# A change to a kernel

A Trainium2 kernel in Tile for eight cores. Each change is traced through the code before it is run; then its result is given, and at the end why.

## The inputs

From the reference program:

~~~python
D_MODEL = 1024
BATCH = 1
SEQ = 512
DEPTH = 1
D_MIX = D_MODEL
D_ATTN = D_MIX // 2
D_LRU = D_MIX - D_ATTN
HEAD_DIM = 64
N_ATTN_HEADS = D_ATTN // HEAD_DIM
N_LRU_BLOCKS = 8
LRU_BLOCK = D_LRU // N_LRU_BLOCKS
CONV_WIDTH = 4
RG_C = 8.0
MOBA_BLOCK = 256
MOBA_TOPK = 3
Q_CHUNK = 32
D_IN = 4 * D_ATTN + 2 * D_LRU
EPS = 1e-6
kernel_name = "hybrid_moba_rglru_adaln"
_drawn_inputs = setup_float32
def setup_float32(seed: int = 0) -> dict:
    key = jax.random.key(0)
    ks = jax.random.split(key, 20)
    f32 = jnp.float32
    L = DEPTH
    nrm = lambda k, shape, s: jax.random.normal(k, shape, f32) * s
    u = jax.random.uniform(ks[13], (L, D_LRU), f32, 0.9, 0.999)
    a0 = u ** (1.0 / RG_C)
    return {
        "x": jax.random.normal(ks[0], (BATCH, SEQ, D_MODEL), f32),
        "c": jax.random.normal(ks[1], (BATCH, D_MODEL), f32),
        "norm_w": 1.0 + nrm(ks[2], (L, D_MODEL), 0.05),
        "ada_w": nrm(ks[3], (L, D_MODEL, 3 * D_MODEL), D_MODEL ** -0.5),
        "ada_b": nrm(ks[4], (L, 3 * D_MODEL), 0.01),
        "w_in": nrm(ks[5], (L, D_MODEL, D_IN), D_MODEL ** -0.5),
        "conv_w": nrm(ks[6], (L, CONV_WIDTH, D_LRU), CONV_WIDTH ** -0.5),
        "conv_b": nrm(ks[7], (L, D_LRU), 0.01),
        "rg_a_w": nrm(ks[8], (L, N_LRU_BLOCKS, LRU_BLOCK, LRU_BLOCK), LRU_BLOCK ** -0.5),
        "rg_a_b": nrm(ks[9], (L, D_LRU), 0.01),
        "rg_x_w": nrm(ks[10], (L, N_LRU_BLOCKS, LRU_BLOCK, LRU_BLOCK), LRU_BLOCK ** -0.5),
        "rg_x_b": nrm(ks[11], (L, D_LRU), 0.01),
        "rg_lambda": jnp.log(a0) - jnp.log1p(-a0),
        "attn_out_norm_w": 1.0 + nrm(ks[14], (L, D_ATTN), 0.05),
        "lru_out_norm_w": 1.0 + nrm(ks[15], (L, D_LRU), 0.05),
        "w_out": nrm(ks[16], (L, D_MIX, D_MODEL), D_MIX ** -0.5),
        "final_norm_w": 1.0 + nrm(ks[17], (D_MODEL,), 0.05),
    }
def setup_float32(seed=0):
    import zlib
    import numpy as np
    out = dict(_drawn_inputs(seed))
    spreads = {}
    factors = {'ada_b': 4.631,
     'conv_b': 8.0,
     'rg_a_b': 59.939,
     'rg_x_b': 23.333,
     'attn_out_norm_w': 3.379,
     'lru_out_norm_w': 3.894}
    for name, (base, spread) in spreads.items():
        noise = np.random.default_rng([zlib.crc32(name.encode()), seed]).standard_normal(out[name].shape)
        drawn = base * np.exp(spread * noise) if base else spread * noise
        out[name] = __import__('jax').numpy.asarray(drawn.astype(out[name].dtype))
    for name, factor in factors.items():
        out[name] = (out[name] * factor).astype(out[name].dtype)
    return out
def setup_inputs():
    return {k: jnp.asarray(v).astype(jnp.bfloat16) for k, v in setup_float32(0).items()}
~~~

## The kernel

This version passes the check below. Lines that stand in the diff are not repeated here, as marked.

~~~python
# ... lines 1 to 5 stand in the diff
AF = mybir.ActivationFunctionType
BF = mybir.dt.bfloat16
F32 = mybir.dt.float32
AX = mybir.AxisListType
R8 = ("core_a", "core_b", "hbm")
# ... lines 11 to 16 stand in the diff
        "c": (None, R8),
        "ada_w": (None, R8, None),
        "conv_w": (None, None, R8),
        "conv_b": (None, R8),
        "rg_a_w": (None, R8, None, None),
        "rg_x_w": (None, R8, None, None),
        "rg_a_b": (None, R8),
        "rg_x_b": (None, R8),
        "rg_lambda": (None, R8),
# ... lines 26 to 40 stand in the diff
    aug = []
    for h in range(8):
        s = 2.0 ** -(h + 1)
# ... lines 44 to 115 stand in the diff
        xssb = st([128, 1], BF, "xssb")
        xssl = st([128, 1], BF, "xssl")
# ... lines 118 to 162 stand in the diff
        V.tensor_scalar_mul(lA[:], rg[:], cv[:, 41:42])
        gbp = ps.tile([128, 2], F32, name="gbp", tag="b5")
        for g in range(2):
            for h in range(2):
                T.matmul(gbp[64 * h:64 * h + 64, g:g + 1], lhsT=rg[0:64, 64 * g:64 * g + 64], rhs=cvb[0:64, :],
# ... lines 168 to 331 stand in the diff
        rz = st([128, 1], F32, "rz")
        S.activation(rz[:], zsp[:], AF.Ln, scale=1.0 / 1024, bias=eps[:])
        S.activation(rz[:], rz[:], AF.Exp, scale=-0.5)
        of = st([128, 512], BF, "of")
        V.tensor_scalar_mul(of[:, 0:256], op[:, 0:256], rz[:])
        S.activation(of[:, 256:512], op[:, 256:512], AF.Copy, scale=rz[:])
        og = st([128, 8, 512], BF, "og")
        with tc.collective(replica_groups=G, shared_outs=[og[:]], sems=1) as cc:
            i1 = cc.remote_dma_broadcast_einops(og[:], of[:], remote_sem=cc.sems[0], repeat="R p f -> S p R f")
            cc.wait_inc(cc.sems[0], i1, acquire=[og[:]])
        ov = out[0].rearrange("(r t) (h f) -> h t r f", r=8, h=2)
        for h in range(2):
            nc.sync.dma_start(out=ov[h], in_=og[64 * h:64 * h + 64, :, :])
~~~

## The check

Each version is built for the chip and then run in the instruction-level simulator with its race detector on. The run must end, and the outputs must be finite and agree with the reference within bounds. A version can fail by a data race, a semaphore race, a deadlock, NaN or inf, wrong values, a read of memory that it has not written, or a refusal by the build. The simulator fills memory that was never written with NaN and refuses most reads of bytes that still belong to an earlier tile. Tile gives a tile its slot at its first write; tiles of one tag take their slots in the order in which the code first writes them, while other ready work may be reordered; a deadlock over slots is found when the kernel is built.

## Change 1, to the kernel above

~~~diff
--- before.py
+++ after.py
@@ -1,5 +1,6 @@
 import numpy as np
 import ml_dtypes
+from contextlib import ExitStack
 from concourse import mybir
 import concourse.bass as bass
 AL = mybir.AluOpType
@@ -11,6 +12,8 @@
 G = [list(range(8))]
 NEG = -1.0e30
 EPS = 1e-6
+LNEXP = "natural_log_exp_and_others"
+SIGT = "sigmoid_and_others"
 def input_shard_spec():
     return {
         "x": (None, R8, None),
@@ -26,15 +29,7 @@
         "attn_out_norm_w": (None, R8),
         "lru_out_norm_w": (None, R8),
     }
-def _tables():
-    bf = ml_dtypes.bfloat16
-    i = np.arange(128)
-    ident = np.eye(128, dtype=np.float32)
-    mq = np.where(i[:, None] >= i[None, :], 0.0, NEG)
-    mk = mq.T
-    bones = ((i[:, None] // 64) == (i[None, :] // 64)).astype(np.float32)
-    pair = ((i[:, None] // 2) == (i[None, :] // 2)).astype(np.float32)
-    consts = np.concatenate([ident, mq, mk, bones, pair], axis=1).astype(bf)
+def _alibi_rows():
     pos = np.arange(512)
     hi, lo = (pos // 256) * 256.0, pos % 256.0
     one = np.ones(512)
@@ -44,72 +39,83 @@
         q = np.stack([one, one, -s * hi, -s * lo])
         k = np.stack([s * hi, s * lo, one, one])
         aug.append(np.stack([q, k], axis=1))
-    return consts, np.stack(aug).astype(bf)
+    return np.stack(aug).astype(ml_dtypes.bfloat16)
 def kernel(tc, ins, outs):
     nc = tc.nc
     V, S, P, T = nc.vector, nc.scalar, nc.gpsimd, nc.tensor
     out = outs[0]
-    consts_np, aug_np = _tables()
-    consts_d = nc.inline_tensor(consts_np, name="ctab")
-    aug_d = nc.inline_tensor(aug_np, name="augtab")
-    from contextlib import ExitStack
+    aug_d = nc.inline_tensor(_alibi_rows(), name="augtab")
     with ExitStack() as es:
         sb = es.enter_context(tc.sbuf_pool(name="sb", bufs=1))
         ps = es.enter_context(tc.psum_pool(name="ps", bufs=1))
+        pid_s = nc.sync.partition_id()
+        pid_a = S.partition_id()
+        es.enter_context(tc.manual_schedule())
         def st(shape, dt, name):
             return sb.tile(shape, dt, name=name)
-        pid = S.partition_id()
         xs = st([128, 512], BF, "xs")
-        nc.sync.dma_start(out=xs[:], in_=ins["x"][0].rearrange("t (h f) -> (t h) f", h=2))
         aw = st([128, 3072], BF, "aw")
-        nc.sync.dma_start(out=aw[:, 0:2048], in_=ins["ada_w"][0][:, 0:2048])
-        cst = st([128, 640], BF, "cst")
-        P.dma_start(out=cst[:], in_=consts_d[:, :])
-        cc_ = st([128, 1], BF, "ccol")
-        S.dma_start(out=cc_[:], in_=ins["c"][0].rearrange("(p o) -> p o", o=1))
+        ccol = st([128, 1], BF, "ccol")
         wi = st([128, 6, 8, 64], BF, "wi")
-        wv = ins["w_in"][0].rearrange("(k p) (s h d) -> s h p k d", p=128, s=6, h=8)
-        for s_ in (4, 2, 0, 1, 3, 5):
-            S.dma_start(out=wi[:, s_], in_=wv[s_][bass.ds(pid, 1)][0])
-        nc.sync.dma_start(out=aw[:, 2048:3072], in_=ins["ada_w"][0][:, 2048:3072])
-        ident, mq, mk = cst[:, 0:128], cst[:, 128:256], cst[:, 256:384]
-        bones, pair = cst[:, 384:512], cst[:, 512:640]
         qT = st([68, 512], BF, "qT")
         kT = st([68, 512], BF, "kT")
-        S.dma_start(out=qT[64:68, :], in_=aug_d[bass.ds(pid, 1), :, 0, :][0])
-        S.dma_start(out=kT[64:68, :], in_=aug_d[bass.ds(pid, 1), :, 1, :][0])
         sv = st([64, 128], BF, "sv")
-        V.memset(sv[:], 0.0)
-        P.dma_start(out=sv[0:24, :], in_=ins["ada_b"][0].rearrange("(g p) -> g p", p=128))
-        P.dma_start(out=sv[24:32, :], in_=ins["norm_w"][0].rearrange("(g p) -> g p", p=128))
-        P.dma_start(out=sv[32:40, :], in_=ins["final_norm_w"].rearrange("(g p) -> g p", p=128))
-        P.dma_start(out=sv[40:42, :], in_=ins["conv_w"][0].rearrange("(a b) d -> a (b d)", a=2))
-        for i, n in enumerate(["conv_b", "rg_a_b", "rg_x_b", "rg_lambda"]):
-            nc.sync.dma_start(out=sv[42 + i:43 + i, :].rearrange("o (r d) -> o r d", r=2),
-                              in_=ins[n][0:1, :].unsqueeze(1).to_broadcast([1, 2, 64]))
-        nc.sync.dma_start(out=sv[46:47, 0:64], in_=ins["attn_out_norm_w"][0:1, :])
-        nc.sync.dma_start(out=sv[46:47, 64:128], in_=ins["lru_out_norm_w"][0:1, :])
         rg = st([128, 192], BF, "rg")
-        for h in range(2):
-            P.dma_start(out=rg[64 * h:64 * h + 64, 0:64], in_=ins["rg_a_w"][0, 0])
-            P.dma_start(out=rg[64 * h:64 * h + 64, 64:128], in_=ins["rg_x_w"][0, 0])
         wo = st([128, 8, 1024], BF, "wo")
-        for h in range(2):
-            for q in range(2):
+        ident = st([128, 128], BF, "ident")
+        mq = st([128, 128], BF, "mq")
+        mk = st([128, 128], BF, "mk")
+        bones = st([128, 128], BF, "bones")
+        pair = st([128, 128], BF, "pair")
+        onesb = st([128, 128], BF, "onesb")
+        wz = st([128, 512], BF, "wz")
+        wv = ins["w_in"][0].rearrange("(k p) (s h d) -> s h p k d", p=128, s=6, h=8)
+        def load_wi(s):
+            nc.sync.dma_start(out=wi[:, s], in_=wv[s][bass.ds(pid_s, 1)][0])
+        nc.sync.dma_start(out=xs[:], in_=ins["x"][0].rearrange("t (h f) -> (t h) f", h=2))
+        nc.sync.dma_start(out=aw[:, 0:1024], in_=ins["ada_w"][0][:, 0:1024])
+        nc.sync.dma_start(out=aw[:, 1024:2048], in_=ins["ada_w"][0][:, 1024:2048])
+        for s in (4, 0, 1, 5, 3, 2):
+            load_wi(s)
+        nc.sync.dma_start(out=aw[:, 2048:3072], in_=ins["ada_w"][0][:, 2048:3072])
+        for q in range(2):
+            for h in range(2):
                 nc.sync.dma_start(
                     out=wo[64 * h:64 * h + 64, 4 * q:4 * q + 4, :],
                     in_=ins["w_out"][0][512 * h + 256 * q:512 * h + 256 * q + 256, :].rearrange("(r d) c -> d r c", d=64))
-        t1 = st([128, 1], F32, "t1")
-        S.activation(t1[:], cc_[:], AF.Exp, scale=-1.0)
-        V.tensor_scalar_add(t1[:], t1[:], 1.0)
-        V.reciprocal(t1[:], t1[:])
-        sc = st([128, 1], BF, "sc")
-        V.tensor_mul(sc[:], t1[:], cc_[:])
-        mps = ps.tile([128, 64], F32, name="mps", tag="b0")
-        for g in range(24):
-            T.matmul(mps[:, g:g + 1], lhsT=aw[:, 128 * g:128 * g + 128], rhs=sc[:], start=True, stop=True)
-        m1 = st([128, 24], F32, "m1")
-        V.tensor_copy(m1[:], mps[:, 0:24])
+        S.dma_start(out=ccol[:], in_=ins["c"][0].rearrange("(p o) -> p o", o=1))
+        S.dma_start(out=sv[0:24, :], in_=ins["ada_b"][0].rearrange("(g p) -> g p", p=128))
+        S.dma_start(out=sv[24:32, :], in_=ins["norm_w"][0].rearrange("(g p) -> g p", p=128))
+        S.preload_act_table_set(LNEXP)
+        V.memset(wz[:], 0.0)
+        V.memset(onesb[:], 1.0)
+        P.memset(ident[:], 0.0)
+        P.affine_select(ident[:], ident[:], pattern=[[-1, 128]], compare_op=AL.not_equal, fill=1.0, base=0, channel_multiplier=1)
+        P.affine_select(pair[:].rearrange("p (c e) -> p c e", e=2), onesb[:].rearrange("p (c e) -> p c e", e=2),
+                        pattern=[[-2, 64], [0, 2]], compare_op=AL.is_ge, fill=0.0, base=0, channel_multiplier=1)
+        P.affine_select(pair[:].rearrange("p (c e) -> p c e", e=2), pair[:].rearrange("p (c e) -> p c e", e=2),
+                        pattern=[[2, 64], [0, 2]], compare_op=AL.is_ge, fill=0.0, base=1, channel_multiplier=-1)
+        for t, n in ((0, "rg_a_w"), (1, "rg_x_w")):
+            for h in range(2):
+                P.dma_start(out=rg[64 * h:64 * h + 64, 64 * t:64 * t + 64], in_=ins[n][0, 0])
+        eps = st([128, 1], F32, "eps")
+        V.memset(eps[:], EPS)
+        tiny = st([128, 1], F32, "tiny")
+        V.memset(tiny[:], 2.0 ** -60)
+        lnh = st([128, 1], F32, "lnh")
+        V.memset(lnh[:], float(0.5 * np.log(2.0)))
+        x2 = st([128, 516], BF, "x2")
+        V.memset(x2[:, 0:4], 0.0)
+        V.memset(bones[:], 0.0)
+        V.memset(bones[0:64, 0:64], 1.0)
+        V.memset(bones[64:128, 64:128], 1.0)
+        vn = st([128, 4, 65], BF, "vn")
+        V.memset(vn[:, :, 64:65], 1.0)
+        wps = ps.tile([128, 512], F32, name="wps", tag="b0")
+        def warm(n, cols=512):
+            for _ in range(n):
+                T.matmul(wps[:, 0:cols], lhsT=wz[:, 0:128], rhs=wz[:, 0:cols], start=True, stop=True)
+        warm(7)
         sq = st([128, 512], BF, "sq")
         xss = st([128, 1], F32, "xss")
         S.activation(sq[:], xs[:], AF.Square, accum_out=xss[:])
@@ -118,45 +124,83 @@
         V.tensor_copy(xssb[:], xss[:])
         V.tensor_sub(xssl[:], xss[:], xssb[:])
         sps = ps.tile([128, 1], F32, name="sps", tag="b1")
-        T.matmul(sps[:], lhsT=pair, rhs=xssb[:], start=True, stop=False)
-        T.matmul(sps[:], lhsT=pair, rhs=xssl[:], start=False, stop=True)
-        eps = st([128, 1], F32, "eps")
-        V.memset(eps[:], EPS)
-        lnh = st([128, 1], F32, "lnh")
-        V.memset(lnh[:], float(np.log(0.5)))
+        T.matmul(sps[:], lhsT=pair[:], rhs=xssb[:], start=True, stop=False)
+        T.matmul(sps[:], lhsT=pair[:], rhs=xssl[:], start=False, stop=True)
+        t1 = st([128, 1], F32, "t1")
+        S.activation(t1[:], ccol[:], AF.Exp, scale=-1.0)
         rx = st([128, 1], F32, "rx")
         S.activation(rx[:], sps[:], AF.Ln, scale=1.0 / 1024, bias=eps[:])
         S.activation(rx[:], rx[:], AF.Exp, scale=-0.5)
+        V.tensor_scalar_add(t1[:], t1[:], 1.0)
+        V.reciprocal(t1[:], t1[:])
+        sc = st([128, 1], BF, "sc")
+        V.tensor_mul(sc[:], t1[:], ccol[:])
         xh = st([128, 512], BF, "xh")
         V.tensor_scalar_mul(xh[:], xs[:], rx[:])
         xtp = ps.tile([128, 4, 64, 2], BF, name="xtp", tag="b2")
         for q in range(4):
-            T.transpose(xtp[:, q].rearrange("p t h -> p (t h)"), xh[:, 128 * q:128 * q + 128], ident)
+            T.transpose(xtp[:, q].rearrange("p t h -> p (t h)"), xh[:, 128 * q:128 * q + 128], ident[:])
         xht = st([128, 2, 4, 64], BF, "xht")
+        V.tensor_copy(xht[:, 0], xtp[:, :, :, 0])
+        S.copy(xht[:, 1], xtp[:, :, :, 1])
+        mps = ps.tile([128, 64], F32, name="mps", tag="b3")
+        for g in range(16):
+            T.matmul(mps[:, g:g + 1], lhsT=aw[:, 128 * g:128 * g + 128], rhs=sc[:], start=True, stop=True)
+        m1 = st([128, 16], F32, "m1")
+        V.tensor_copy(m1[:], mps[:, 0:16])
+        e1 = st([128, 8, 16], F32, "e1")
+        xg = [st([128, 8, 256], BF, f"xg{i}") for i in range(2)]
+        with tc.collective(replica_groups=G, shared_outs=[e1[:], xg[0][:], xg[1][:]], sems=3) as cc:
+            i2 = [cc.remote_dma_broadcast_einops(xg[0][:], xht[:, 0].rearrange("p q t -> p (q t)"),
+                                                 remote_sem=cc.sems[1], repeat="R p f -> S p R f")]
+            i1 = cc.remote_dma_broadcast_einops(e1[:], m1[:], remote_sem=cc.sems[0], repeat="R p f -> S p R f")
+            i2.append(cc.remote_dma_broadcast_einops(xg[1][:], xht[:, 1].rearrange("p q t -> p (q t)"),
+                                                     remote_sem=cc.sems[2], repeat="R p f -> S p R f"))
+            cc.wait_inc(cc.sems[0], i1, acquire=[e1[:]])
+            for i in range(2):
+                cc.wait_inc(cc.sems[1 + i], i2[i], acquire=[xg[i][:]])
+        S.dma_start(out=qT[64:68, :], in_=aug_d[bass.ds(pid_a, 1), :, 0, :][0])
+        S.dma_start(out=kT[64:68, :], in_=aug_d[bass.ds(pid_a, 1), :, 1, :][0])
+        P.dma_start(out=sv[40:42, :], in_=ins["conv_w"][0].rearrange("(a b) d -> a (b d)", a=2))
+        for i, n in enumerate(["conv_b", "rg_a_b", "rg_x_b", "rg_lambda"]):
+            P.dma_start(out=sv[42 + i:43 + i, :].rearrange("o (r d) -> o r d", r=2),
+                        in_=ins[n][0:1, :].unsqueeze(1).to_broadcast([1, 2, 64]))
+        svp = ps.tile([128, 32], BF, name="svp", tag="b4")
+        T.transpose(svp[:], sv[0:32, :], ident[0:32, 0:32])
+        cv = st([128, 64], F32, "cv")
+        V.tensor_copy(cv[:, 0:32], svp[:])
+        warm(8)
+        md = st([128, 24], F32, "md")
+        V.tensor_reduce(md[:, 0:16], e1[:].rearrange("p r g -> p g r"), axis=AX.X, op=AL.add)
+        V.tensor_add(md[:, 0:16], md[:, 0:16], cv[:, 0:16])
+        sca = st([128, 8], F32, "sca")
+        V.scalar_tensor_tensor(sca[:], md[:, 8:16], 1.0, cv[:, 24:32], op0=AL.add, op1=AL.mult)
+        hT = [st([128, 512], BF, f"hT{k}") for k in range(8)]
+        for k in (0, 1, 2, 3, 4, 5, 6, 7):
+            o = hT[k][:].rearrange("p (r t) -> p r t", r=8)
+            i_ = xg[k // 4][:].rearrange("p r (k t) -> p r k t", k=4)[:, :, k % 4]
+            if k in (2, 5, 7):
+                S.activation(o, i_, AF.Identity, scale=sca[:, k:k + 1], bias=md[:, k:k + 1])
+            else:
+                V.tensor_scalar(o, i_, sca[:, k:k + 1], md[:, k:k + 1], op0=AL.mult, op1=AL.add)
+        P.dma_start(out=sv[32:40, :], in_=ins["final_norm_w"].rearrange("(g p) -> g p", p=128))
+        P.dma_start(out=sv[46:47, 0:64], in_=ins["attn_out_norm_w"][0:1, :])
+        P.dma_start(out=sv[46:47, 64:128], in_=ins["lru_out_norm_w"][0:1, :])
+        V.memset(mq[:], 0.0)
+        P.affine_select(mq[:], mq[:], pattern=[[-1, 128]], compare_op=AL.is_ge, fill=NEG, base=0, channel_multiplier=1)
+        V.memset(mk[:], 0.0)
+        P.affine_select(mk[:], mk[:], pattern=[[1, 128]], compare_op=AL.is_ge, fill=NEG, base=0, channel_multiplier=-1)
+        pl = ps.tile([128, 512], F32, name="pl", tag="b1")
+        for k in range(8):
+            for i in range(2):
+                T.matmul(pl[64 * i:64 * i + 64, :], lhsT=wi[:, 4, k, :], rhs=hT[k][:], start=(k == 0), stop=(k == 7))
+        svq = ps.tile([128, 32], BF, name="svq", tag="b4")
+        T.transpose(svq[:, 0:15], sv[32:47, :], ident[32:47, 32:47])
+        V.tensor_copy(cv[:, 32:47], svq[:, 0:15])
+        cvb = st([128, 1], BF, "cvb")
+        V.tensor_copy(cvb[:], svq[:, 10:11])
         for h in range(2):
-            V.tensor_copy(xht[:, h], xtp[:, :, :, h])
-        xrp = ps.tile([128, 4, 64, 2], BF, name="xrp", tag="b3")
-        for q in range(4):
-            T.transpose(xrp[:, q].rearrange("p t h -> p (t h)"), xs[:, 128 * q:128 * q + 128], ident)
-        xrt = st([128, 2, 4, 64], BF, "xrt")
-        for h in range(2):
-            S.copy(xrt[:, h], xrp[:, :, :, h])
-        e1 = st([128, 8, 24], F32, "e1")
-        xg = st([128, 8, 512], BF, "xg")
-        with tc.collective(replica_groups=G, shared_outs=[e1[:], xg[:]], sems=2) as cc:
-            i1 = cc.remote_dma_broadcast_einops(e1[:], m1[:], remote_sem=cc.sems[0], repeat="R p f -> S p R f")
-            i2 = cc.remote_dma_broadcast_einops(xg[:], xht[:].rearrange("p h q t -> p (h q t)"),
-                                                remote_sem=cc.sems[1], repeat="R p f -> S p R f")
-            cc.wait_inc(cc.sems[0], i1, acquire=[e1[:]])
-            cc.wait_inc(cc.sems[1], i2, acquire=[xg[:]])
-        svp = ps.tile([128, 64], BF, name="svp", tag="b4")
-        T.transpose(svp[:], sv[:], ident[0:64, 0:64])
-        cv = st([128, 64], F32, "cv")
-        V.tensor_copy(cv[:], svp[:])
-        cvb = st([128, 1], BF, "cvb")
-        V.tensor_copy(cvb[:], svp[:, 42:43])
-        for h in range(2):
-            V.tensor_copy(rg[64 * h:64 * h + 64, 128:192], cst[64 * h:64 * h + 64, 64 * h:64 * h + 64])
+            P.tensor_copy(rg[64 * h:64 * h + 64, 128:192], ident[64 * h:64 * h + 64, 64 * h:64 * h + 64])
         lB = st([128, 192], BF, "lB")
         lA = st([128, 192], BF, "lA")
         V.tensor_scalar_mul(lB[:], rg[:], cv[:, 40:41])
@@ -168,164 +212,173 @@
                          start=True, stop=True)
         gb = st([128, 2], F32, "gb")
         V.tensor_add(gb[:], gbp[:], cv[:, 43:45])
-        V.tensor_scalar_mul(gb[:], gb[:], 0.5)
         ab = st([128, 1], F32, "ab")
         S.activation(ab[:], cv[:, 45:46], AF.Abs)
         S.activation(ab[:], ab[:], AF.Exp, scale=-1.0)
         S.activation(ab[:], ab[:], AF.Ln, bias=1.0)
+        S.preload_act_table_set(SIGT)
         mn = st([128, 1], F32, "mn")
         V.tensor_scalar(mn[:], cv[:, 45:46], -1.0, 0.0, op0=AL.mult, op1=AL.max)
         V.tensor_add(mn[:], mn[:], ab[:])
-        p4 = st([128, 1], F32, "p4")
-        n4 = st([128, 1], F32, "n4")
-        V.tensor_scalar_mul(p4[:], mn[:], 4.0)
-        V.tensor_scalar_mul(n4[:], mn[:], -4.0)
-        nwh = st([128, 1], F32, "nwh")
-        V.tensor_scalar_mul(nwh[:], cv[:, 46:47], 0.5)
+        p8 = st([128, 1], F32, "p8")
+        n8 = st([128, 1], F32, "n8")
+        V.tensor_scalar_mul(p8[:], mn[:], 8.0)
+        V.tensor_scalar_mul(n8[:], mn[:], -8.0)
         dgf = st([128, 8, 128], BF, "dgf")
         for m in range(8):
-            P.tensor_scalar_mul(dgf[:, m], ident, cv[:, 32 + m:33 + m])
-        onesb = st([128, 128], BF, "onesb")
-        V.memset(onesb[:], 1.0)
-        md = st([128, 24], F32, "md")
-        V.tensor_reduce(md[:], e1[:].rearrange("p r g -> p g r"), axis=AX.X, op=AL.add)
-        V.tensor_add(md[:], md[:], cv[:, 0:24])
-        sca = st([128, 8], F32, "sca")
-        V.tensor_scalar_add(sca[:], md[:, 8:16], 1.0)
-        V.tensor_mul(sca[:], sca[:], cv[:, 24:32])
-        hT = st([128, 8, 512], BF, "hT")
-        xgv = xg[:].rearrange("p r (k t) -> p r k t", k=8)
+            P.tensor_scalar(dgf[:, m], ident[:], cv[:, 32 + m:33 + m], 1.0, op0=AL.mult, op1=AL.mult)
+        V.tensor_copy(x2[0:64, 4:516], pl[0:64, :])
+        S.copy(x2[64:128, 3:515], pl[64:128, :])
+        pq = ps.tile([128, 512], F32, name="pq", tag="b2")
         for k in range(8):
-            o = hT[:, k].rearrange("p (r t) -> p r t", r=8)
-            if k % 3 == 2:
-                S.activation(o, xgv[:, :, k], AF.Identity, scale=sca[:, k:k + 1], bias=md[:, k:k + 1])
-            else:
-                V.tensor_scalar(o, xgv[:, :, k], sca[:, k:k + 1], md[:, k:k + 1], op0=AL.mult, op1=AL.add)
-        def proj(tag, s0, s1):
-            p = ps.tile([128, 512], F32, name="pj" + tag, tag=tag)
-            for i, s in enumerate((s0, s1)):
-                for k in range(8):
-                    T.matmul(p[64 * i:64 * i + 64, :], lhsT=wi[:, s, k, :], rhs=hT[:, k], start=(k == 0), stop=(k == 7))
-            return p
-        pl = proj("b6", 2, 4)
-        pq = proj("b7", 0, 1)
-        pz = proj("b5", 3, 5)
-        x2 = st([128, 516], BF, "x2")
-        V.memset(x2[:, 0:4], 0.0)
-        V.tensor_copy(x2[0:64, 4:516], pl[64:128, :])
-        S.copy(x2[64:128, 3:515], pl[64:128, :])
-        vT = st([64, 512], BF, "vT")
-        V.tensor_copy(vT[:], pl[0:64, :])
-        S.mul(qT[0:64, :], pq[0:64, :], 0.125)
-        S.copy(kT[0:64, :], pq[64:128, :])
-        gp = ps.tile([128, 2, 256], F32, name="gp", tag="b0")
-        xcp = ps.tile([128, 256], F32, name="xcp", tag="b1")
+            for i in range(2):
+                T.matmul(pq[64 * i:64 * i + 64, :], lhsT=wi[:, i, k, :], rhs=hT[k][:], start=(k == 0), stop=(k == 7))
+        gp = ps.tile([128, 2, 256], F32, name="gp", tag="b5")
+        xcp = ps.tile([128, 256], F32, name="xcp", tag="b6")
         for g in range(3):
             for h in range(2):
                 dst = (gp[64 * h:64 * h + 64, g, :] if g < 2 else xcp[64 * h:64 * h + 64, :])
                 T.matmul(dst, lhsT=lA[:, 64 * g:64 * g + 64], rhs=x2[:, 256 * h + 3:256 * h + 259], start=True, stop=False)
                 T.matmul(dst, lhsT=lB[:, 64 * g:64 * g + 64], rhs=x2[:, 256 * h + 1:256 * h + 257], start=False, stop=True)
-        thr = st([128, 256], F32, "thr")
-        thi = st([128, 256], F32, "thi")
-        S.activation(thr[:], gp[:, 0], AF.Tanh, scale=0.5, bias=gb[:, 0:1])
-        S.activation(thi[:], gp[:, 1], AF.Tanh, scale=0.5, bias=gb[:, 1:2])
-        xc = st([128, 256], F32, "xc")
-        V.tensor_scalar_add(xc[:], xcp[:], cv[:, 42:43])
+        sgr = st([128, 256], F32, "sgr")
+        sgi = st([128, 256], F32, "sgi")
+        S.activation(sgr[:], gp[:, 0], AF.Sigmoid, bias=gb[:, 0:1])
+        tn = st([128, 256], F32, "tn")
+        S.activation(tn[:], sgr[:], AF.Tanh, scale=p8[:])
+        S.activation(sgi[:], gp[:, 1], AF.Sigmoid, bias=gb[:, 1:2])
+        ix = st([128, 256], F32, "ix")
+        V.scalar_tensor_tensor(ix[:], xcp[:], cv[:, 42:43], sgi[:], op0=AL.add, op1=AL.mult)
+        V.tensor_scalar_mul(qT[0:64, :], pq[0:64, :], 0.125)
+        S.copy(kT[0:64, :], pq[64:128, :])
+        pz = ps.tile([128, 512], F32, name="pz", tag="b3")
+        for k in range(8):
+            for i in range(2):
+                T.matmul(pz[64 * i:64 * i + 64, :], lhsT=wi[:, 3 + 2 * i, k, :], rhs=hT[k][:], start=(k == 0), stop=(k == 7))
+        sz = st([128, 512], BF, "sz")
+        S.activation(sz[:], pz[:], AF.Sigmoid)
+        S.preload_act_table_set(LNEXP)
+        gz = st([128, 512], BF, "gz")
+        nm = st([128, 4], F32, "nm")
+        dg = st([128, 4, 128], BF, "dg")
+        pt = st([128, 4, 4, 128], BF, "pt")
+        stags = {3: "b7", 2: "b1", 1: "b7", 0: "b1"}
+        ttags = {3: "b2", 2: "b4", 1: "b2", 0: "b4"}
+        sps_, tps_ = {}, {}
+        def scores(i):
+            sp = sps_[i] = ps.tile([128, 512], F32, name=f"sp{i}", tag=stags[i])
+            n = 128 * (i + 1)
+            T.matmul(sp[:, 0:n], lhsT=qT[:, 128 * i:128 * i + 128], rhs=kT[:, 0:n], start=True, stop=False)
+            T.matmul(sp[:, n - 128:n], lhsT=ident[:], rhs=mq[:], start=False, stop=True)
+            V.tensor_reduce(nm[:, i:i + 1], sp[:, 0:n], axis=AX.X, op=AL.max, negate=True)
+            V.tensor_scalar_mul(dg[:, i], ident[:], nm[:, i:i + 1])
+        def scoresT(i):
+            tp = tps_[i] = ps.tile([128, 4, 128], F32, name=f"tp{i}", tag=ttags[i])
+            for j in range(i + 1):
+                T.matmul(tp[:, j], lhsT=kT[:, 128 * j:128 * j + 128], rhs=qT[:, 128 * i:128 * i + 128], start=True, stop=False)
+                if j == i:
+                    T.matmul(tp[:, j], lhsT=ident[:], rhs=mk[:], start=False, stop=False)
+                T.matmul(tp[:, j], lhsT=onesb[:], rhs=dg[:, i], start=False, stop=True)
+            S.activation(pt[:, i, 0:i + 1], tp[:, 0:i + 1], AF.Exp)
+        scores(3)
+        l1 = st([128, 256], F32, "l1")
+        l2 = st([128, 256], F32, "l2")
+        S.activation(l1[:], tn[:], AF.Ln, bias=tiny[:])
+        S.activation(l2[:], tn[:], AF.Ln, bias=1.0)
+        V.tensor_sub(l1[:], l1[:], l2[:])
         la = st([128, 256], F32, "la")
-        S.activation(la[:], thr[:], AF.Exp, scale=n4[:], bias=n4[:])
-        tn = st([128, 256], F32, "tn")
-        S.activation(tn[:], thr[:], AF.Tanh, scale=p4[:], bias=p4[:])
-        thz = st([128, 512], BF, "thz")
-        S.activation(thz[:], pz[:], AF.Tanh, scale=0.5)
-        zs = st([128, 512], BF, "zs")
-        S.activation(zs[:], pz[:], AF.Copy, scale=nwh[:])
-        gz = st([128, 512], BF, "gz")
-        V.scalar_tensor_tensor(gz[:], thz[:], 1.0, zs[:], op0=AL.add, op1=AL.mult)
-        a2 = st([128, 256], F32, "a2")
-        P.tensor_mul(a2[:], la[:], la[:])
-        w = st([128, 256], F32, "w")
-        V.scalar_tensor_tensor(w[:], a2[:], 1.0, tn[:], op0=AL.add, op1=AL.mult)
-        V.tensor_scalar_max(w[:], w[:], 2.0 ** -60)
-        S.activation(w[:], w[:], AF.Ln)
-        S.activation(w[:], w[:], AF.Exp, scale=0.5, bias=lnh[:])
-        ix = st([128, 256], F32, "ix")
-        V.scalar_tensor_tensor(ix[:], thi[:], 1.0, xc[:], op0=AL.add, op1=AL.mult)
+        S.activation(la[:], sgr[:], AF.Exp, scale=n8[:])
+        S.activation(l1[:], l1[:], AF.Exp, scale=0.5, bias=lnh[:])
+        scores(2)
+        vp = ps.tile([128, 4, 64], F32, name="vp", tag="b0")
+        for j in range(4):
+            for k in range(8):
+                T.matmul(vp[:, j], lhsT=hT[k][:, 128 * j:128 * j + 128], rhs=wi[:, 2, k, :], start=(k == 0), stop=(k == 7))
+        scoresT(3)
         bb = st([128, 256], F32, "bb")
-        V.tensor_mul(bb[:], w[:], ix[:])
+        V.tensor_mul(bb[:], l1[:], ix[:])
         hh = st([128, 256], F32, "hh")
         V.tensor_tensor_scan(hh[0:64, :], la[0:64, :], bb[0:64, :], 0.0, op0=AL.mult, op1=AL.add)
         h0 = st([128, 1], F32, "h0")
+        scores(1)
+        V.tensor_copy(vn[:, :, 0:64], vp[:])
+        scoresT(2)
+        scores(0)
+        scoresT(1)
+        scoresT(0)
         V.tensor_copy(h0[64:128, :], hh[0:64, 255:256])
         V.tensor_tensor_scan(hh[64:128, :], la[64:128, :], bb[64:128, :], h0[64:128, :], op0=AL.mult, op1=AL.add)
-        vtp = ps.tile([128, 4, 64], BF, name="vtp", tag="b4")
-        for j in range(4):
-            T.transpose(vtp[:, j], vT[:, 128 * j:128 * j + 128], ident[0:64, 0:64])
-        vn = st([128, 4, 128], BF, "vn")
-        V.memset(vn[:, :, 64:128], 1.0)
-        V.tensor_copy(vn[:, :, 0:64], vtp[:])
-        pv = ps.tile([128, 512], F32, name="pv", tag="b6")
-        nm = st([128, 4], F32, "nm")
-        dg = st([128, 4, 128], BF, "dg")
-        pt = st([128, 4, 4, 128], BF, "pt")
-        stags = {3: "b2", 2: "b3", 1: "b2", 0: "b3"}
-        ttags = {3: "b7", 2: "b5", 1: "b7", 0: "b5"}
+        V.tensor_mul(gz[:], pz[:], sz[:])
+        pv = ps.tile([128, 4, 65], F32, name="pv", tag="b6")
         for i in (3, 2, 1, 0):
-            sp = ps.tile([128, 512], F32, name=f"sp{i}", tag=stags[i])
-            n = 128 * (i + 1)
-            T.matmul(sp[:, 0:n], lhsT=qT[:, 128 * i:128 * i + 128], rhs=kT[:, 0:n], start=True, stop=False)
-            T.matmul(sp[:, n - 128:n], lhsT=ident, rhs=mq, start=False, stop=True)
-            V.tensor_reduce(nm[:, i:i + 1], sp[:, 0:n], axis=AX.X, op=AL.max, negate=True)
-            V.tensor_scalar_mul(dg[:, i], ident, nm[:, i:i + 1])
-            tp = ps.tile([128, 4, 128], F32, name=f"tp{i}", tag=ttags[i])
             for j in range(i + 1):
-                T.matmul(tp[:, j], lhsT=kT[:, 128 * j:128 * j + 128], rhs=qT[:, 128 * i:128 * i + 128], start=True, stop=False)
-                if j == i:
-                    T.matmul(tp[:, j], lhsT=ident, rhs=mk, start=False, stop=False)
-                T.matmul(tp[:, j], lhsT=onesb[:], rhs=dg[:, i], start=False, stop=True)
-            S.activation(pt[:, i, 0:i + 1], tp[:, 0:i + 1], AF.Exp)
-            for j in range(i + 1):
-                T.matmul(pv[:, 128 * i:128 * i + 128], lhsT=vn[:, j], rhs=pt[:, i, j], start=(j == 0), stop=(j == i))
-        rc = st([64, 512], F32, "rc")
-        V.reciprocal(rc[:], pv[64:128, :])
-        ya = st([64, 512], BF, "ya")
-        V.tensor_mul(ya[:], pv[0:64, :], rc[:])
+                T.matmul(pv[:, i], lhsT=pt[:, i, j], rhs=vn[:, j], start=(j == 0), stop=(j == i))
+        rc = st([128, 4, 1], F32, "rc")
+        V.reciprocal(rc[:], pv[:, :, 64:65])
+        yq = st([128, 4, 64], BF, "yq")
+        V.tensor_mul(yq[:], pv[:, :, 0:64], rc[:].to_broadcast([128, 4, 64]))
+        yt = ps.tile([64, 512], BF, name="yt", tag="b5")
+        for i in range(4):
+            T.transpose(yt[:, 128 * i:128 * i + 128], yq[:, i], ident[:])
         pay = st([128, 8, 2, 64], BF, "pay")
-        V.tensor_mul(pay[0:64, :, 0], ya[:].rearrange("p (s t) -> p s t", s=8), gz[0:64, :].rearrange("p (s t) -> p s t", s=8))
-        S.activation(pay[0:64, :, 1], ya[:].rearrange("p (s t) -> p s t", s=8), AF.Square)
+        nw = cv[:, 46:47]
         for h in range(2):
             hv = hh[64 * h:64 * h + 64, :].rearrange("p (s t) -> p s t", s=4)
             gv = gz[64:128, 256 * h:256 * h + 256].rearrange("p (s t) -> p s t", s=4)
-            V.tensor_mul(pay[64:128, 4 * h:4 * h + 4, 0], hv, gv)
+            V.scalar_tensor_tensor(pay[64:128, 4 * h:4 * h + 4, 0], gv, nw[64:128], hv, op0=AL.mult, op1=AL.mult)
             S.activation(pay[64:128, 4 * h:4 * h + 4, 1], hv, AF.Square)
+        yv = yt[:].rearrange("p (s t) -> p s t", s=8)
+        S.activation(pay[0:64, :, 1], yv, AF.Square)
+        V.scalar_tensor_tensor(pay[0:64, :, 0], yv, nw[0:64], gz[0:64, :].rearrange("p (s t) -> p s t", s=8),
+                               op0=AL.mult, op1=AL.mult)
         yr = st([128, 8, 2, 64], BF, "yr")
         with tc.collective(replica_groups=G, shared_outs=[yr[:]], sems=1) as cc:
             i1 = cc.remote_dma_broadcast_einops(yr[:].rearrange("p s a t -> p s (a t)"), pay[:].rearrange("p s a t -> p s (a t)"),
                                                 remote_sem=cc.sems[0], rearrange="R p S f -> S p R f")
             cc.wait_inc(cc.sems[0], i1, acquire=[yr[:]])
-        ssp = ps.tile([128, 64], F32, name="ssp", tag="b0")
+        mps2 = ps.tile([128, 64], F32, name="mps2", tag="b3")
+        for g in range(16, 24):
+            T.matmul(mps2[:, g:g + 1], lhsT=aw[:, 128 * g:128 * g + 128], rhs=sc[:], start=True, stop=True)
+        m2 = st([128, 8], F32, "m2")
+        V.tensor_copy(m2[:], mps2[:, 16:24])
+        e2 = st([128, 8, 8], F32, "e2")
+        with tc.collective(replica_groups=G, shared_outs=[e2[:]], sems=1) as cc:
+            i1 = cc.remote_dma_broadcast_einops(e2[:], m2[:], remote_sem=cc.sems[0], repeat="R p f -> S p R f")
+            cc.wait_inc(cc.sems[0], i1, acquire=[e2[:]])
+        xrp = ps.tile([128, 4, 64, 2], BF, name="xrp", tag="b7")
+        for q in range(4):
+            T.transpose(xrp[:, q].rearrange("p t h -> p (t h)"), xs[:, 128 * q:128 * q + 128], ident[:])
+        xrt = st([128, 2, 4, 64], BF, "xrt")
+        for h in range(2):
+            S.copy(xrt[:, h], xrp[:, :, :, h])
+        ssp = ps.tile([128, 64], F32, name="ssp", tag="b1")
         for r in range(8):
-            T.matmul(ssp[:], lhsT=bones, rhs=yr[:, r, 1], start=(r == 0), stop=(r == 7))
+            T.matmul(ssp[:], lhsT=bones[:], rhs=yr[:, r, 1], start=(r == 0), stop=(r == 7))
         rs = st([128, 64], F32, "rs")
         S.activation(rs[:], ssp[:], AF.Ln, scale=1.0 / 512, bias=eps[:])
         rsb = st([128, 64], BF, "rsb")
         S.activation(rsb[:], rs[:], AF.Exp, scale=-0.5)
         yn = st([128, 8, 64], BF, "yn")
         V.tensor_mul(yn[:], yr[:, :, 0], rsb[:].unsqueeze(1).to_broadcast([128, 8, 64]))
-        zp = ps.tile([128, 8, 64], F32, name="zp", tag="b1")
+        V.tensor_reduce(md[:, 16:24], e2[:].rearrange("p r g -> p g r"), axis=AX.X, op=AL.add)
+        V.tensor_add(md[:, 16:24], md[:, 16:24], cv[:, 16:24])
+        zp = [ps.tile([128, 4, 64], F32, name=f"zp{i}", tag=t) for i, t in ((0, "b2"), (1, "b4"))]
         z = st([128, 8, 64], BF, "z")
         zq = st([128, 8, 64], BF, "zq")
-        op = ps.tile([128, 512], F32, name="op", tag="b2")
-        zsp = ps.tile([128, 1], F32, name="zsp", tag="b3")
+        op = ps.tile([128, 512], F32, name="op", tag="b5")
+        zsp = ps.tile([128, 1], F32, name="zsp", tag="b6")
         xrv = xrt[:].rearrange("p h q t -> p (h q) t")
-        for m in range(8):
-            for r in range(8):
-                T.matmul(zp[:, m], lhsT=wo[:, r, 128 * m:128 * m + 128], rhs=yn[:, r], start=(r == 0), stop=(r == 7))
-        for m in range(8):
-            V.scalar_tensor_tensor(z[:, m], zp[:, m], md[:, 16 + m:17 + m], xrv[:, m], op0=AL.mult, op1=AL.add)
-            hf, q = m // 4, m % 4
-            T.matmul(op[64 * hf:64 * hf + 64, 128 * q:128 * q + 128], lhsT=z[:, m], rhs=dgf[:, m], start=True, stop=True)
         for hf in range(2):
+            for m in range(4 * hf, 4 * hf + 4):
+                for r in range(8):
+                    T.matmul(zp[hf][:, m - 4 * hf], lhsT=wo[:, r, 128 * m:128 * m + 128], rhs=yn[:, r], start=(r == 0), stop=(r == 7))
+        for hf in range(2):
+            for m in range(4 * hf, 4 * hf + 4):
+                V.scalar_tensor_tensor(z[:, m], zp[hf][:, m - 4 * hf], md[:, 16 + m:17 + m], xrv[:, m], op0=AL.mult, op1=AL.add)
             S.activation(zq[:, 4 * hf:4 * hf + 4], z[:, 4 * hf:4 * hf + 4], AF.Square)
+        for hf in range(2):
+            for m in range(4 * hf, 4 * hf + 4):
+                q = m % 4
+                T.matmul(op[64 * hf:64 * hf + 64, 128 * q:128 * q + 128], lhsT=z[:, m], rhs=dgf[:, m], start=True, stop=True)
         for hf in range(2):
             for m in range(8):
                 T.matmul(zsp[64 * hf:64 * hf + 64, :], lhsT=zq[:, m], rhs=onesb[:, 0:1], start=(m == 0), stop=(m == 7))
~~~

### Trace

1. The hunks, in order.
 - Imports and constants: `ExitStack`, `LNEXP`, `SIGT`.
 - `_tables` becomes `_alibi_rows`. The constants are now built on chip as `ident`, `mq`, `mk`, `bones`, `pair`, `onesb`.
 - Setup: `tc.manual_schedule()`, `pid_s`/`pid_a`, DMAs moved between queues, no memset of `sv`, warm-up matmuls into `wps` (b0).
 - First exchange: `e1` [128,8,16], two `xg` tiles, three semaphores. `cv` is filled in two parts, from `svp` and `svq` (b4).
 - `hT` becomes eight tiles. Projections go to `pl` b1, `pq` b2, `pz` b3, `vp` b0.
 - Gates use Sigmoid. The square root goes through `l1`, `l2`.
 - Attention: `scores`/`scoresT` are split, `pv` is [128,4,65] on b6, `yt` on b5.
 - Tail: `mps2` b3, exchange `e2`, `xrp` b7, `zp` as two tiles on b2/b4, `op` b5, `zsp` b6.

2. Generated constants. `ident`: value p - j, `not_equal` keeps 0 and fills 1 where p = j. `pair`: the first select keeps ones where p - 2c >= 0, the second where 2c + 1 - p >= 0, so p is 2c or 2c+1, equal to the old i//2 test. `mq` keeps 0 where p >= j and `mk` where j >= p, else -1e30, as in the old arrays. `bones` is two 64-blocks of ones over zeros. `onesb` is set by `V.memset` before the select reads it. The in-place selects map each element to itself, so each Q7 core stays on its own partitions.

3. Is `sv` read where nothing wrote? `svp` reads `sv[0:32]`: rows 0..23 are `ada_b`, 24..31 `norm_w`. `svq` reads `sv[32:47]`: 32..39 `final_norm_w`, 40..41 `conv_w`, 42..45 the four vectors, 46 in two 64-column halves. Rows 47..63 are never read. `cv[:, 32:47]` takes `svq[:, 0:15]`, so column 42 comes from `svq` column 10, which is what `cvb` copies. The highest `cv` column read is 46. Closed.

4. The transpose to `svq[:, 0:15]` has an odd count of 2-byte elements. The Trainium skill (PSUM) says elements go out in pairs and an odd count zeroes the half-word after the last. That is column 15 of a 32-column tile, which nothing reads. The run starts at the tile's beginning, so each pair is an aligned word. Input and `ident[32:47, 32:47]` both start at partition 32, a legal row-tile start. No quoted rule refuses the odd length; a small builder risk remains.

5. PSUM slots, one per tag, taken in program order. Does any later tile write before the earlier one's last reader in the code?
 - b0: `wps`, last `warm(8)`, then `vp`.
 - b1: `sps` (read for `rx`), `pl` (both `x2` copies precede `scores(2)`), `sp2`, `sp0`, `ssp`.
 - b2: `xtp`, `pq` (the `qT`, `kT` copies precede `scoresT(3)`), `tp3`, `tp1`, `zp[0]`.
 - b3: `mps` (copied to `m1`), `pz`, whose last reader is `V.tensor_mul(gz[:], pz[:], sz[:])`; `mps2` is later.
 - b4: `svp`, `svq`, `tp2`, `tp0`, `zp[1]`.
 - b5: `gbp`, `gp`, `yt`, `op`. b6: `xcp` (read into `ix`), `pv`, `zsp`. b7: `sp3`, `sp1`, `xrp`.
 Each reader precedes its successor's first write, so fixed order makes no slot cycle.

6. Accumulation groups. `pl`, `pq`, `pz` interleave i = 0, 1 per k, but at partitions 0..63 and 64..127: different quadrants, so one start does not clear the other's bits. `vp`, `tp`, `pv`, `zp` finish each group before the next start in the bank. For `tp3`, j = 0: start, then `onesb` with stop; j = 3: start, `mk`, `onesb`. A later start clears bits, not data. `op` groups are single matmuls. `pv` is 4·65·4 = 1040 bytes and fits one bank.

7. First exchange. `xht[:, 0]` goes to `xg[0]`, `xht[:, 1]` to `xg[1]`; k = 4h + q is read as `xg[k // 4]`, q = k % 4. k = 0 reads tile 0 block 0, k = 5 tile 1 block 1, k = 7 tile 1 block 3: the former order. Semaphores 0, 1, 2 pair one broadcast each with one wait, and the acquire names that destination. `md[:, 0:16]` is reduced from 16 columns; `md[:, 16:24]` comes from `e2`, whose source `mps2[:, 16:24]` is written by g = 16..23, and it is filled before `z`. All destinations are separate tiles, written only by their exchange. The collective's internals are not printed.

8. Fixed order across engines: does an instruction wait for something behind it on its own queue? PE: `pl` needs `hT`; `svq` needs the P DMAs, issued before; `gbp` needs `cvb`; `gp` needs `x2`, `lA`, `lB`; `vp` needs `hT` and `wi`. ACT: the `qT`/`kT` rows are loaded before use. DVE: `bb` needs `l1` from ACT, which needs only `tn` and `l2`'s subtraction. `V.tensor_sub(l1...)` stands before the last `l1` Exp needs it. No cycle appears.

9. Convolution input. `pl` holds slice 4 in both halves; `x2[0:64, 4:516]` and `x2[64:128, 3:515]` are filled, columns 0..3 zeroed earlier. For h = 1 the reads are columns 259..514 and 257..512, so the unwritten upper column 515 is not touched.

10. Gate algebra. Formerly r = (1 + tanh(u/2))/2 and `la` = exp(-4·mn·(1 + thr)); now exp(-8·mn·r), equal. With t = tanh(8·mn·r), 1 - a² = 2t/(1 + t). `l1 - l2` is ln(t/(1 + t)), and exp(0.5·that + 0.5·ln 2) is the square root. `ix` now carries the full sigmoid, where the old half sat in `lnh`. `gb` loses its 0.5 because Sigmoid takes the full argument. t = 0 is guarded by `tiny`. The factor `nw` leaves `gz` and enters both `pay` products once.

11. Activation tables. The `SIGT` preload comes after the Ln of `ab`; then only copies, Sigmoid and Tanh run until the `LNEXP` preload. The skill's ScalarE page puts sigmoid and tanh in `sigmoid_and_others`, exp and ln in the other set. Exp, Ln, Square, Abs otherwise run under `LNEXP`; the page counts cheap functions as filler in every set.

12. Attention. `tp[:, j]` has keys on partitions; `pt` as stationary with `vn[:, j]` [128,65] gives queries on partitions and the sum in column 64, set to 1 by memset while columns 0..63 come from `vp`. `yq` divides, and the transpose of [128,64] gives `yt` [64,128] per i. Shapes agree, and each `dg` slice is written before its `scoresT`.

13. Is the `pay` product legal for h = 0? `gv` starts at partition 64 and `hv` at 0, with `nw[64:128]` on `gv`'s quadrant. The skill's VectorE page warns of a hang when a later exposed instruction's second read shares a quadrant with this one's, here quadrants 0 and 1. The h = 1 product reads `hv` at quadrant 2, so it does not overlap; the later `yv` product has one SBUF tensor input. The page also names a back-end refusal for differing starts, listing `tensor_tensor` alongside `scalar_tensor_tensor`. The removed `V.tensor_mul(pay[64:128...], hv, gv)` had the same 0/64 starts and was built, which is evidence that this build does not apply it, though the new opcode keeps a little doubt. Other mixed operands take one tensor from PSUM and one from SBUF, as allowed.

14. Tail. `zp[hf][:, m - 4*hf]` covers m = 0..7; `z` and `zq` are fully written before `op` and `zsp`. `wo` rows are loaded for r = 0..7 in halves q. `xrt` comes from raw `xs`, as before.

15. No fault follows from any step. The riskiest new access is the partial `sv` read, closed by `T.transpose(svq[:, 0:15], sv[32:47, :], ident[32:47, 32:47])` with every row 32..46 loaded. Residual doubt lies in the builder's view of the odd transpose and the mixed-quadrant product, and in the collectives under manual order. The forecast is a pass.

Verdict before the run: it passes the check (chance of passing: 82 in 100).

### Result

The version passed the check.

## Why change 1 passed

A near version deadlocked:

~~~text
concourse.bass_interp.DeadlockException: Deadlock detected!
Tile pz_383 (needed by I-384, InstMatmult from kernel.py::256) is waiting for a slot of tag 'b3' of pool 'ps' (bufs=1); all of that tag's slots are held by mps_202.
If the tiles on a line above must be live at the same time, raise bufs= for their tag or give some of them another tag.
Core 0, ins I-385, InstMatmult from kernel.py::256 deadlocked waiting for instruction I-384, InstMatmult from kernel.py::256 to start in instruction I-385
Core 0, ins I-386, InstMatmult from kernel.py::256 deadlocked waiting for instruction I-385, InstMatmult from kernel.py::256 to start in instruction I-386
[cut]
~~~

From that version to this one:

~~~diff
--- before.py
+++ after.py
@@ -325,7 +325,5 @@
             hv = hh[64 * h:64 * h + 64, :].rearrange("p (s t) -> p s t", s=4)
             gv = gz[64:128, 256 * h:256 * h + 256].rearrange("p (s t) -> p s t", s=4)
-            V.scalar_tensor_tensor(pay[64:128, 4 * h:4 * h + 4, 0], hv, cv[64 * h:64 * h + 64, 46:47] if h else nw[64:128],
-                                   gv, op0=AL.mult, op1=AL.mult) if h else \
-                V.scalar_tensor_tensor(pay[64:128, 0:4, 0], gv, nw[64:128], hv, op0=AL.mult, op1=AL.mult)
+            V.scalar_tensor_tensor(pay[64:128, 4 * h:4 * h + 4, 0], gv, nw[64:128], hv, op0=AL.mult, op1=AL.mult)
             S.activation(pay[64:128, 4 * h:4 * h + 4, 1], hv, AF.Square)
         yv = yt[:].rearrange("p (s t) -> p s t", s=8)
@@ -338,8 +336,9 @@
                                                 remote_sem=cc.sems[0], rearrange="R p S f -> S p R f")
             cc.wait_inc(cc.sems[0], i1, acquire=[yr[:]])
+        mps2 = ps.tile([128, 64], F32, name="mps2", tag="b3")
         for g in range(16, 24):
-            T.matmul(mps[:, g:g + 1], lhsT=aw[:, 128 * g:128 * g + 128], rhs=sc[:], start=True, stop=True)
+            T.matmul(mps2[:, g:g + 1], lhsT=aw[:, 128 * g:128 * g + 128], rhs=sc[:], start=True, stop=True)
         m2 = st([128, 8], F32, "m2")
-        V.tensor_copy(m2[:], mps[:, 16:24])
+        V.tensor_copy(m2[:], mps2[:, 16:24])
         e2 = st([128, 8, 8], F32, "e2")
         with tc.collective(replica_groups=G, shared_outs=[e2[:]], sems=1) as cc:
~~~

The most fragile place is PSUM tag `b3`, one slot shared by `mps`, `pz` and the late gate matmuls for columns 16 to 23. This version splits that work. `V.tensor_copy(m1[:], mps[:, 0:16])` is the last use of `mps`, so its slot is free before the first write of `pz`. The late columns go to a separate tile, `mps2 = ps.tile([128, 64], F32, name="mps2", tag="b3")`. It is first written after `V.tensor_mul(gz[:], pz[:], sz[:])`, the last reader of `pz`.

The near version instead wrote `mps[:, g:g + 1]` for g = 16..23 and copied `mps[:, 16:24]`, both after `pz`. `mps` was therefore live across the first write of `pz`. The message names this: `pz_383`, needed by I-384, waits for the `b3` slot "held by mps_202", with `bufs=1`. The release needed PE matmuls that the code places behind those of `pz`, and `tc.manual_schedule()` appears in the printed code. I-385 and I-386 then queue behind I-384.

The rule comes from the message and from the slot statement under "The check": with one slot per tag, a tile's last use must not be held behind the first write of the tag's next tile, as the fixed PE order held it in the near version. The other hunk swaps the operands of the h = 1 product, which stays the same apart from the order of multiplication.

The trace in hindsight. The forecast was right. Step 5 decided it: its `b3` entry places `mps` (copied to `m1`), `pz` with the `gz` product as last reader, and `mps2` later, which is exactly the order the near version broke. The result settles, for this build and simulator, the doubts of steps 4 and 13: the 15-column transpose and the product with operands starting at partitions 0 and 64 were accepted. It settles neither for a chip (not run). Step 7 noted that the collective's internals are not printed; step 13 leaned on the removed `V.tensor_mul` having been built. The near version's fault is absent here.

To carry over. When late work is split off or a schedule is fixed by hand, check for every one-slot PSUM tag that each tile's last use in the code, including late matmuls into the same tile, precedes the first write of the tag's next tile.
